# A change to a kernel

A Trainium2 kernel in Tile. Each change is traced through the code before it is run; then its result is given, and at the end why.

## The inputs

From the reference program:

~~~python
D_MODEL = 1024
BATCH = 1
SEQ = 512
DEPTH = 1
CHUNK = 64
Q_BLOCK = 128
EPS = 1e-6
D_FF = 2816
N_MOD = 9
GDN_HEADS = 4
GDN_DK = 128
GDN_DV = 128
CONV_K = 4
MLA_HEADS = 4
MLA_NOPE = 128
MLA_ROPE = 64
MLA_V = 128
MLA_Q_LORA = 384
MLA_KV_LORA = 256
ROPE_BASE = 10000.0
GDN_WIDTH = GDN_HEADS * GDN_DV
MLA_WIDTH = MLA_HEADS * MLA_V
MIX_WIDTH = GDN_WIDTH + MLA_WIDTH
IN_SPLITS = (GDN_HEADS * GDN_DK,
             GDN_HEADS * GDN_DK,
             GDN_WIDTH,
             GDN_WIDTH,
             GDN_HEADS,
             GDN_HEADS,
             MLA_Q_LORA,
             MLA_KV_LORA,
             MLA_ROPE)
N_IN = sum(IN_SPLITS)
IN_OFFSETS = tuple(int(o) for o in np.cumsum(IN_SPLITS)[:-1])
kernel_name = "hybrid_gdn_mla_macaron_adaln_block"
~~~

The reference program's inputs, by name, type and shape:

~~~text
x: float32 [1, 512, 1024]
c: float32 [1, 1024]
positions: int32 [1, 512]
w_ada: float32 [1, 1024, 9216]
b_ada: float32 [1, 9216]
ffn1_w_in: float32 [1, 1024, 5632]
ffn1_w_out: float32 [1, 2816, 1024]
w_in: float32 [1, 1024, 2760]
gdn_conv_w: float32 [1, 4, 1536]
gdn_a_log: float32 [1, 4]
gdn_dt_bias: float32 [1, 4]
gdn_norm_w: float32 [1, 128]
mla_q_norm_w: float32 [1, 384]
mla_w_uq: float32 [1, 384, 768]
mla_kv_norm_w: float32 [1, 256]
mla_w_ukv: float32 [1, 256, 1024]
qkn_q_nope: float32 [1, 128]
qkn_q_rope: float32 [1, 64]
qkn_k_nope: float32 [1, 128]
qkn_k_rope: float32 [1, 64]
mla_out_norm_w: float32 [1, 128]
w_out: float32 [1, 1024, 1024]
ffn2_w_in: float32 [1, 1024, 5632]
ffn2_w_out: float32 [1, 2816, 1024]
~~~

## The kernel

This version passes the check below. Parts that the changes do not touch are left out, as marked.

~~~python
import math
from contextlib import contextmanager
import numpy as np
import concourse.bass as bass
import concourse.tile as tile
from concourse import mybir
from concourse.masks import make_identity
from concourse._compat import with_exitstack
F32 = mybir.dt.float32
F32R = mybir.dt.float32r
I32 = mybir.dt.int32
AF = mybir.ActivationFunctionType
ALU = mybir.AluOpType
AX = mybir.AxisListType
P = 128
NT = 512
D = 1024
KT = D // P
NB = NT // P
DFF = 2816
FT = DFF // P
# ... lines 22 to 27 stand in the diff
        for g in list(gens):
            if next(g, "end") == "end":
                gens.remove(g)
class Side:
    def __init__(self, wide=1):
        self.todo, self.open, self.wide, self.at = [], [], wide, 0
    def add(self, *gens):
        self.todo.extend(gens)
    def step(self, n=1):
        for _ in range(n):
            while len(self.open) < self.wide and self.todo:
                self.open.append(self.todo.pop(0))
            if not self.open:
                return
            self.at %= len(self.open)
            if next(self.open[self.at], "end") == "end":
                self.open.pop(self.at)
            else:
                self.at += 1
# ... lines 47 to 49 left out
class Rates:
    def __init__(self, sides, rates):
        self.sides, self.rates, self.at = sides, rates, 0
    def step(self, n=1):
        self.at += n
        for side, r in zip(self.sides, self.rates):
            side.step(int(self.at * r + .01) - int((self.at - n) * r + .01))
class Block:
    def __init__(self, ctx, tc, ins, out):
        self.ctx, self.tc, self.nc, self.ins, self.out = ctx, tc, tc.nc, ins, out
        self.cp = ctx.enter_context(tc.tile_pool(name="cp", bufs=1))
        self.sp = ctx.enter_context(tc.tile_pool(name="sp", bufs=4))
        self.wp = ctx.enter_context(tc.tile_pool(name="wp", bufs=4))
        self.slots = ctx.enter_context(tc.tile_pool(name="slots", bufs=56))
        self.late = None
        self.psa = ctx.enter_context(tc.tile_pool(name="psa", bufs=3, space=bass.MemoryType.PSUM))
        self.psb = ctx.enter_context(tc.tile_pool(name="psb", bufs=5, space=bass.MemoryType.PSUM))
        self.n = 0
        self.mod = {}
        self.specs, self.ready = [], []
        self.tabled = None
    def name(self, s):
        self.n += 1
        return f"{s}{self.n}"
    def slot(self, dt=F32, s="s", late=False):
        pool = self.slots if not (late and self.late) else self.late
        return pool.tile([P, NT], dt, tag="slot", name=self.name(s))
    def const(self, shape, dt=F32, s="c"):
        n = self.name(s)
        return self.cp.tile(shape, dt, tag=n, name=n)
    def small(self, w, s="m", bufs=4):
        return self.sp.tile([P, w], F32, tag=f"{s}{w}", name=self.name(s), bufs=bufs)
    def acc(self):
        return self.psa.tile([P, NT], F32, tag="a", name=self.name("pa"))
    def aux(self):
        return self.psb.tile([P, NT], F32, tag="b", name=self.name("pb"))
    def load(self, dst, src):
        return self.nc.sync.dma_start(dst, src)
    @contextmanager
    def traced(self):
        every = self.nc.cur_bb.bb.instructions
        last, found = every[-1], []
        yield found
        found += every[next(k for k in reversed(range(len(every))) if every[k] is last) + 1:]
    def follow(self, ins, name):
        self.tc.add_manual_dep(ins, name, mybir.DependencyInfo(
            mybir.DependencyClass.NoSync, mybir.DependencyReason.DATA), reason="issue order")
    @contextmanager
    def in_order(self):
        with self.traced() as block:
            yield
        self.ends = {}
        for i in block:
            if i.engine in self.ends:
                self.follow(i, self.ends[i.engine])
            self.ends[i.engine] = i.name
    @contextmanager
    def matmuls_in_order(self, after=None):
# ... lines 108 to 117 left out
    def behind(self):
        ends = self.ends
        with self.traced() as block:
            yield
        for i in block:
            if i.engine in ends:
                self.follow(i, ends[i.engine])
    def table(self, *args, **kw):
        ins = self.nc.scalar.activation(*args, **kw).ins
        if self.tabled:
            self.follow(ins, self.tabled)
        self.tabled = ins.name
    def rsqrt(self, v, n, y=None, t=None):
        nc = self.nc
        y = self.small(n, "ry", bufs=6) if y is None else y
# ... lines 133 to 140 left out
        for _ in range(3):
# ... lines 142 to 145 left out
    def split_w(self, raw, hi, lo):
        self.nc.scalar.copy(hi, raw)
        self.nc.vector.tensor_tensor(out=lo, in0=raw, in1=hi.bitcast(F32), op=ALU.subtract)
    def w_tiles(self):
        t = lambda dt, tag: self.wp.tile([P, 8, P], dt, tag=tag, name=self.name(tag))
        return t(F32, "wr"), t(F32R, "wh"), t(F32R, "wl")
    def unit(self, src, kts=8):
        raw, hi, lo = self.w_tiles()
        self.load(raw[:, :kts, :], src.rearrange("(k p) f -> p k f", p=P))
        self.split_w(raw[:, :kts, :], hi[:, :kts, :], lo[:, :kts, :])
        return hi, lo
    def unit_wide(self, src):
        raw, hi, lo = self.w_tiles()
        self.load(raw.rearrange("p (k e) f -> p k (e f)", k=4), src.rearrange("(k p) f -> p k f", p=P))
        self.split_w(raw, hi, lo)
        half = lambda w, e: w.rearrange("p (k e) f -> p k e f", k=4)[:, :, e, :]
        return [(half(hi, e), half(lo, e)) for e in range(2)]
    def unit_krab(self):
        w = self.ins["w_in"][0]
        raw, hi, lo = self.w_tiles()
        self.nc.gpsimd.memset(raw[:, :, 72:], 0.0)
        self.load(raw[:, :, 0:64], w[:, 2696:2760].rearrange("(k p) f -> p k f", p=P))
        self.load(raw[:, :, 64:72], w[:, 2048:2056].rearrange("(k p) f -> p k f", p=P))
        self.split_w(raw, hi, lo)
        return hi, lo
# ... lines 171 to 184 stand in the diff
        self.specs.append(self.unit_krab)
        for c0 in (512, 0, 1024, 1536):
            for h in range(4):
                cols(w, c0 + h * P)
# ... lines 189 to 195 stand in the diff
    def next_unit(self, ahead=1):
        self.prefetch(1 + ahead)
        return self.ready.pop(0)
    def mm3(self, out, wh, wl, xh, xl, start, stop):
        mm = self.nc.tensor.matmul
        mm(out, wh, xh, start=start, stop=False)
        mm(out, wh, xl, start=False, stop=False)
        mm(out, wl, xh, start=False, stop=stop)
    def dense(self, p, unit, xs, ts=slice(0, NT), k0=0, k1=KT, last=KT - 1, off=0):
        hi, lo = unit
        for k in range(k0, k1):
            xh, xl = xs[k + off]
            self.mm3(p[:, ts], hi[:, k, :], lo[:, k, :], xh[:, ts], xl[:, ts], k + off == 0, k + off == last)
    def setup(self):
        nc, ins = self.nc, self.ins
        self.vecs = self.slot(s="vecs")[:, :P]
        self.load(self.vecs[72:80, :], ins["c"].rearrange("o (t p) -> (o t) p", p=P))
        self.load(self.vecs[0:72, :], ins["b_ada"].rearrange("o (t p) -> (o t) p", p=P))
        xd = ins["x"][0]
        self.xtok = [[self.slot(s="xt") for _ in range(2)] for _ in range(NB)]
        for b in range(NB):
            for j in range(2):
                self.load(self.xtok[b][j], xd[b * P:(b + 1) * P, j * NT:(j + 1) * NT])
        self.ident = self.const([P, P], s="ident")
        make_identity(nc, self.ident)
        self.ones = self.const([P, P], s="ones")
        nc.gpsimd.memset(self.ones, 1.0)
        self.mhalf = self.const([P, 16], s="mhalf")
        nc.gpsimd.memset(self.mhalf, -0.5)
        nc.scalar.activation(self.small(1, "warm"), self.ones[:, 0:1], AF.Silu)
    def phase0(self):
        nc = self.nc
        xall = self.const([P, KT, NT], s="xT")
        self.xT = [xall[:, t, :] for t in range(KT)]
        ss = self.const([P, 2 * NB], s="ss")
# ... lines 231 to 233 left out
        self.sc = self.const([P, 8], s="sc")
        nc.scalar.activation(self.sc, pv[:, 72:80], AF.Silu)
        self.vT = self.const([P, 72], s="vT")
        nc.vector.tensor_copy(self.vT, pv[:, :72])
        self.sel4 = self.const([P, 1], s="sel4")
# ... lines 239 to 244 left out
        tiles = [(b, j) for b in range(NB) for j in range(2)]
# ... lines 246 to 263 left out
        def weights(kt):
            raw, hi, lo = loads[kt][1]
# ... lines 266 to 282 left out
        hh, hl = self.h[0]
        nc.scalar.activation(hh, t, AF.Identity, scale=self.c2[:, 0:1], bias=self.c1[:, 0:1])
# ... lines 285 to 289 left out
        for kt in range(KT):
            (hi, lo), (xh, xl) = w, self.h[kt]
            more = kt + 1 < KT
            if kt + 2 < KT:
                loads.append(self.phase0_load(kt + 2))
            if kt == 0:
                for j in range(6):
                    nc.tensor.matmul(pu[j], hi[:, j, :], xh, start=True, stop=False)
                rb = self.spread_diag(dg, NB)
            for j in range(6):
# ... lines 300 to 303 left out
                if j == 2 and more:
                    columns(kt + 1, *cols)
                    self.modulate([kt + 1], slice(0, NT), rb, self.c2, self.c1)
                    if kt == 0:
                        w = weights(kt + 1)
                if kt > 0:
                    self.mm3(pu[j], hi[:, j, :], lo[:, j, :], xh, xl, False, kt == KT - 1)
                else:
                    nc.tensor.matmul(pu[j], hi[:, j, :], xl, start=False, stop=False)
                    nc.tensor.matmul(pu[j], lo[:, j, :], xh, start=False, stop=False)
        return pu
    def phase0_load(self, kt):
        a1, win = self.ins["w_ada"][0], self.ins["ffn1_w_in"][0]
        a = self.p0.tile([P, KT, 2, P], F32, tag="ar", name=self.name("ar"))
        w = self.w_tiles()
        def ada():
            for m in range(2):
                self.load(a[:, :, m, :], a1[:, m * D + kt * P:m * D + (kt + 1) * P].rearrange("(k p) n -> p k n", p=P))
        ada()
        self.loaded = self.load(w[0][:, :6, :].rearrange("p (m j) f -> p m (j f)", m=2),
                  win[kt * P:(kt + 1) * P, :].rearrange("p (m f) -> p m f", m=2)[:, :, :384])
        return a, w
    def phase0_cols(self, kt, a):
        nc = self.nc
        pg = self.aux()
        for q in range(4):
            for e in range(2):
                kc = 2 * q + e
                nc.tensor.matmul(pg[32 * q:32 * q + 32, :256], self.sc[:, kc:kc + 1].to_broadcast([P, 32]),
                                 a[:, kc], start=(e == 0), stop=(e == 1), tile_position=(0, 32 * q))
        sg = self.slot(s="sg")[:, :256]
        nc.scalar.copy(sg, pg[:, :256])
# ... lines 336 to 341 stand in the diff
        nc = self.nc
        n = r.shape[1]
        dg = self.slot(s="dg")
        for i in range(n):
            nc.vector.tensor_scalar(out=dg[:, i * P:(i + 1) * P], in0=self.ident, scalar1=r[:, i:i + 1], scalar2=None,
                                    op0=ALU.mult)
        return dg
    def spread_diag(self, dg, n):
# ... lines 350 to 352 left out
        rb = self.slot(s="rb")
        nc.scalar.copy(rb[:, :n * P], pr[:, :n * P])
        return rb
    def modulate(self, kts, ts, rb, scale, shift):
        nc = self.nc
        w = ts.stop - ts.start
        def low(kt, t):
            hh, hl = self.h[kt]
            nc.vector.scalar_tensor_tensor(out=hl[:, ts], in0=t[:, :w], scalar=shift[:, kt:kt + 1],
                                           in1=hh[:, ts].bitcast(F32), op0=ALU.add, op1=ALU.subtract)
        last = None
        for kt in kts:
            t = self.slot(s="hm")
            nc.vector.scalar_tensor_tensor(out=t[:, :w], in0=self.xT[kt][:, ts], scalar=scale[:, kt:kt + 1], in1=rb[:, :w],
                                           op0=ALU.mult, op1=ALU.mult)
            nc.scalar.activation(self.h[kt][0][:, ts], t[:, :w], AF.Identity, bias=shift[:, kt:kt + 1])
            if last:
                low(*last)
            last = (kt, t)
        low(*last)
    def square_in(self, t, ts, acc):
        nc = self.nc
        w = ts.stop - ts.start
        if t == 0:
            nc.scalar.activation(acc[:, ts], self.xT[t][:, ts], AF.Square)
            return
        sq = self.slot(s="sq")
# ... lines 380 to 394 stand in the diff
        with self.matmuls_in_order(self.last_mm):
# ... lines 396 to 402 stand in the diff
                    drain(nb)
                    self.prefetch(1)
        return ps
    def colsum(self, sq):
        nc = self.nc
        n = sq.shape[1] // P
        pc = self.aux()
# ... lines 410 to 417 left out
    def ada_rest(self, groups, late=False):
        nc = self.nc
        a1 = self.ins["w_ada"][0]
        waiting = None
        def pair(kc, o):
            src = a1[kc * P:(kc + 2) * P, o:o + NT]
            if late:
                a = [self.slot(s="ar") for _ in range(2)]
                for e in range(2):
                    self.load(a[e], src[e * P:(e + 1) * P])
                return a
            a = self.early.tile([P, 2, NT], F32, tag="ar", name=self.name("ar"), bufs=3)
            self.load(a, src.rearrange("(k p) n -> p k n", p=P))
            return [a[:, e] for e in range(2)]
        for g in groups:
            accs = []
            for c in range(4 * g, min(4 * g + 4, 14)):
                acc = self.slot(s="aa") if late else self.early.tile([P, NT], F32, tag="aa", name=self.name("aa"), bufs=6)
                for kc in range(0, KT, 2):
                    for e, a in enumerate(pair(kc, 2 * D + c * NT)):
                        sc = self.sc[:, kc + e:kc + e + 1]
                        if kc + e == 0:
                            nc.vector.tensor_scalar(out=acc, in0=a, scalar1=sc, scalar2=None, op0=ALU.mult)
                        else:
                            nc.vector.scalar_tensor_tensor(out=acc, in0=a, scalar=sc, in1=acc, op0=ALU.mult, op1=ALU.add)
                    yield
                    if waiting and kc in (2, 4):
                        if next(waiting, "end") == "end":
                            waiting = None
                accs.append(acc)
            waiting = self.ada_columns(g, accs)
        yield
        yield
        for _ in waiting:
            yield
            yield
    def ada_columns(self, g, accs):
# ... lines 455 to 467 left out
        src = pt.rearrange("p (s q) -> p s q", s=4)[:, :, 0:32 * n:32]
        bias = self.vT[:, 16 + 16 * g:16 + 16 * g + 4 * n].rearrange("p (q s) -> p s q", s=4)
        nc.vector.tensor_tensor(out=col.rearrange("p (q s) -> p s q", s=4), in0=src, in1=bias, op=ALU.add)
        for h in range(n // 2):
            j = 2 + 2 * g + h
            part = col[:, 8 * h:8 * h + 8]
# ... lines 474 to 478 left out
    def glu(self, pg, pu, late=False):
        nc = self.nc
        s = self.slot(s="sg")
        nc.scalar.activation(s, pg, AF.Silu)
        a = self.slot(s="af")
        nc.vector.tensor_tensor(out=a, in0=s, in1=pu, op=ALU.mult)
        ah, al = self.slot(F32R, "ah", late), self.slot(F32R, "al", late)
        nc.scalar.copy(ah, a)
        nc.vector.tensor_tensor(out=al, in0=a, in1=ah.bitcast(F32), op=ALU.subtract)
        return ah, al
    def proj(self, p=None):
        u = self.next_unit()
        p = p or self.acc()
        self.dense(p, u, self.h)
        return p
    def late_enter(self, n):
        self.late_pool = self.tc.tile_pool(name="late", bufs=n)
        self.late = self.late_pool.__enter__()
    def late_exit(self):
        self.late_pool.__exit__(None, None, None)
        self.late = None
    def ffn1(self):
        with self.tc.tile_pool(name="p0", bufs=3) as self.p0:
            with self.in_order():
                pu = self.phase0()
        self.late_pool = self.tc.tile_pool(name="early", bufs=4)
        self.early = self.late_pool.__enter__()
        with self.behind():
            act = [self.glu(pu[f], pu[3 + f]) for f in range(3)]
        side, consts = Side(), Side()
        side.add(self.ada_rest((0, 1)))
        consts.add(self.mixer_consts())
        def units(f0, f1):
            for f in range(f0, f1):
                ps = []
                for _ in range(2):
                    u, p = self.next_unit(), self.acc()
                    for k in (0, 4):
                        self.dense(p, u, self.h, k0=k, k1=k + 4)
                    side.step()
                    ps.append(p)
                side.step(1)
                consts.step()
                act.append(self.glu(*ps, f >= 17))
        with self.behind():
            units(3, 6)
        units(6, 17)
        side.flush()
        self.late_exit()
# ... lines 528 to 542 stand in the diff
                u = units[i] if units else self.next_unit()
                if fine:
                    self.dense(p, u, act, ts, 0, 4, FT - 1, k0)
                    yield
# ... lines 547 to 575 stand in the diff
            drain(parts(last + 1, ha, units))
            self.new_h()
            na = self.norm_half(0, accum, norm)
            for i, _ in enumerate(parts(last + 1, hb, units, True)):
                if i in (1, 3, 4):
                    next(na, None)
                if i % 2:
                    self.prefetch(i // 2 + 1)
            for i, _ in enumerate(parts(last, hb)):
                drain(na)
                self.prefetch(3)
        return self.norm_half(1, accum, norm)
    def store(self, t, blocks):
        nc = self.nc
        b0, n = blocks[0], len(blocks)
        p = self.aux()
        for i, b in enumerate(blocks):
            nc.tensor.transpose(p[:, i * P:(i + 1) * P], self.xT[t][:, b * P:(b + 1) * P], self.ident)
        o = self.slot(s="o")
        nc.scalar.copy(o[:, :n * P], p[:, :n * P])
# ... lines 596 to 609 stand in the diff
        nc, ins = self.nc, self.ins
        cw = self.slot(s="cw")[:57, :P]
        pos_i = self.slot(I32, s="posi")[:NB, :P]
        vb = self.const([P, 136], s="vb")
        with self.tc.issue_after(self.loaded.ins):
            self.load(cw[:48, :], ins["gdn_conv_w"][0].rearrange("j (t p) -> (j t) p", p=P))
            self.load(pos_i, ins["positions"].rearrange("o (b p) -> (o b) p", p=P))
            row = 48
            self.vcol = {}
            for name, n in (("mla_q_norm_w", 3), ("mla_kv_norm_w", 2), ("gdn_norm_w", 1), ("qkn_q_nope", 1),
                            ("qkn_k_nope", 1), ("mla_out_norm_w", 1)):
                self.load(cw[row:row + n, :], ins[name].rearrange("o (t p) -> (o t) p", p=P))
# ... lines 622 to 624 left out
            for name, n in (("gdn_a_log", 4), ("gdn_dt_bias", 4), ("qkn_q_rope", 64), ("qkn_k_rope", 64)):
                self.load(vb[:, o:o + n], ins[name][0].partition_broadcast(P))
# ... lines 627 to 631 left out
        self.cwT = self.const([P, 57], s="cwT")
# ... lines 633 to 638 left out
        pos = self.const([P, NB], s="pos")
# ... lines 640 to 652 left out
        for nm, gain, sc in (("q", self.gqr, 192.0 ** -0.5), ("k", self.gkr, 1.0)):
            both = self.slot(s="rope").rearrange("p (e b c) -> p e b c", e=2, b=NB)
            c, s = both[:, 0], both[:, 1]
            for j in range(2):
                gj = gain[:, 32 * j:32 * j + 32].unsqueeze(1).to_broadcast([P, NB, 32])
                go = gain[:, 32 - 32 * j:64 - 32 * j].unsqueeze(1).to_broadcast([P, NB, 32])
# ... lines 659 to 708 left out
        for _ in range(2):
# ... lines 710 to 741 left out
    def split(self, src, nm):
        nc = self.nc
        hi, lo = self.slot(F32R, nm + "h"), self.slot(F32R, nm + "l")
# ... lines 745 to 747 left out
    def mul(self, out, a, b, eng=None):
        (eng or self.nc.vector).tensor_tensor(out=out, in0=a, in1=b, op=ALU.mult)
# ... lines 750 to 756 left out
    def latents(self, nb):
# ... lines 758 to 762 left out
        ps = self.first_units(3, nb, 1, (6, 15, 14))
        def gather(ps):
            parts, acc = [], None
            for p in ps:
# ... lines 767 to 769 left out
                if acc is None:
                    acc = sq
# ... lines 772 to 775 left out
        qp, acc = gather(ps)
        ps = [pk]
# ... lines 778 to 780 left out
        kp, acc = gather(ps)
# ... lines 782 to 787 left out
    def lifts(self, lq, wq, lkv, wkv, s):
# ... lines 789 to 799 left out
        drain(gates)
    def up_weight(self, name, gain, kts, width):
# ... lines 802 to 809 left out
        for g in range(2):
            parts = []
            for kt in range(kts):
                hi, lo = self.slot(F32R, "uh"), self.slot(F32R, "ul")
# ... lines 814 to 823 left out
        ts = slice(b * P, (b + 1) * P)
        for kt, (wh, wl) in enumerate(ws):
# ... lines 826 to 828 left out
    def up(self, lat, ws, width):
        parts, r = lat
        out = [[None, None] for _ in range(NB)]
        for g in range(2):
            for b in range(NB):
                p = self.up_mm(parts, ws[g], width, b)
                t = self.slot(s="upo")
                self.nc.scalar.activation(t[:, :width], p[:, :width], AF.Copy, scale=r[:, b:b + 1])
                out[b][g] = t
                yield
        return out
    def up_kv(self, lat, ws, gen):
        nc = self.nc
        parts, r = lat
# ... lines 843 to 854 left out
    def gates(self):
# ... lines 856 to 858 left out
        t4 = lambda x: x.rearrange("p (b h) -> p b h", b=NB)
# ... lines 860 to 885 left out
        pg = self.aux()
# ... lines 887 to 893 left out
        self.eG, self.eD, self.gl = sm("eG"), sm("eD"), sm("gl")
# ... lines 895 to 928 left out
        nc.scalar.activation(a, p, AF.Copy, scale=wj(3))
# ... lines 930 to 955 left out
        self.kt = []
# ... lines 957 to 970 left out
    def by_pairs(self, dst, h, ed, kh, x):
        nc = self.nc
        pa = self.aux()
        for p in range(NB):
            ps = slice(p * P, (p + 1) * P)
            nc.tensor.matmul(pa[:, ps], kh[:, ps], x[:, ps], start=True, stop=True)
        for p in range(NB):
            ps = slice(p * P, (p + 1) * P)
# ... lines 979 to 982 left out
        self.at = [self.slot(s="at") for _ in range(NB)]
# ... lines 984 to 1032 left out
    def inverse(self, p):
# ... lines 1034 to 1036 left out
        at = self.at[p]
# ... lines 1038 to 1046 left out
        py = self.aux()
# ... lines 1048 to 1059 left out
        py, y = self.aux(), self.slot(s="Y")
# ... lines 1061 to 1083 left out
        py, y = self.aux(), self.slot(s="Y")
# ... lines 1085 to 1105 left out
        kt = self.kt[p]
# ... lines 1107 to 1127 left out
    def recur(self, p):
# ... lines 1129 to 1131 left out
        S, last = self.S, p == NB - 1
        ts = slice(p * P, (p + 1) * P)
# ... lines 1134 to 1178 left out
        on = self.head_scale(self.o[p], r)
# ... lines 1180 to 1185 left out
        ts = slice(p * P, (p + 1) * P)
# ... lines 1187 to 1199 left out
        on = self.slot(s="on")
# ... lines 1201 to 1208 left out
        self.nc.scalar.activation(t, pt, AF.Copy, scale=gain)
        return t
    def prep_q(self, q):
        nc = self.nc
        room = self.slot(s="sq3")
        s3, ve = room[:, :48], room[:, 48:80]
# ... lines 1215 to 1223 left out
        s3 = s3.rearrange("p (q e) -> p q e", e=3)
# ... lines 1225 to 1307 left out
    def attend(self, i, g, v):
        nc = self.nc
        n = (i + 1) * P
        ts = slice(i * P, (i + 1) * P)
        heads = (2 * g, 2 * g + 1)
        ps = [self.aux() for _ in heads]
# ... lines 1314 to 1330 left out
        both = 2 * n <= NT
        pT = []
        for e in range(2):
            if e == 0 or not both:
                pt = self.aux()
            at = e * n if both else 0
# ... lines 1337 to 1364 left out
        on = self.head_scale(self.ao[h], r)
# ... lines 1366 to 1372 left out
        nc.scalar.activation(mh, pt, AF.Copy, scale=gain)
        nc.vector.scalar_tensor_tensor(out=ml, in0=pt, scalar=gain, in1=mh.bitcast(F32), op0=ALU.mult, op1=ALU.subtract)
    def mixer(self, nb):
# ... lines 1376 to 1381 left out
        self.ao, self.al, self.left, self.mixed = [None] * 4, [None] * 4, [NB] * 2, [None] * 8
# ... lines 1383 to 1434 left out
        accum = self.slot(s="na")
# ... lines 1436 to 1443 left out
        while self.wk[1] is None or deltas.open or deltas.todo:
            chain.step(2)
            deltas.step()
            rest.step(4)
            if not rest.open and not rest.todo:
                fill.step(1)
        def loosely(side, n):
# ... lines 1451 to 1457 stand in the diff
            for p in range(NB):
                while self.wk[p] is None:
                    loosely(chain, 1)
                for _ in self.recur(p):
                    loosely(chain, 2)
                    loosely(rest, 4)
                    if not rest.open and not rest.todo:
# ... lines 1465 to 1468 left out
                if p == 1:
                    def half():
                        while len(gated.todo) + len(gated.open) > 2:
                            yield
                        yield from self.out_half(0, accum)
                    fill.add(half())
            while rest.open or rest.todo:
                loosely(rest, 1)
# ... lines 1477 to 1486 stand in the diff
            if t % 2 == 0:
                u = self.next_unit(ahead=1)
            p = self.acc()
            for k in range(4):
                self.dense(p, u[t % 2], self.mixed[4:], k0=k, k1=k + 1, last=3)
                if k < 3:
                    yield
            nc.vector.scalar_tensor_tensor(out=self.xT[t], in0=p, scalar=self.mod[5][:, t:t + 1], in1=self.xT[t],
                                           op0=ALU.mult, op1=ALU.add)
            yield
    def out_half(self, half, accum, na=None):
        nc = self.nc
        ts = slice(half * HALF, half * HALF + HALF)
        if half == 0:
            self.wide = []
        for t in range(KT):
            if half == 0 and t % 2 == 0:
                self.wide.append(self.next_unit(ahead=1 if t < 6 else 0))
            if half == 1 and t > 0 and t % 2 == 0:
                self.prefetch(t // 2)
            p = self.acc()
            self.dense(p, self.wide[t // 2][t % 2], self.mixed, ts, k1=4, last=3)
            yield
            nc.vector.scalar_tensor_tensor(out=self.xT[t][:, ts], in0=p[:, ts], scalar=self.mod[5][:, t:t + 1],
                                           in1=self.xT[t][:, ts], op0=ALU.mult, op1=ALU.add)
            self.square_in(t, ts, accum)
            if na and t in (1, 2, 5):
                next(na, None)
@with_exitstack
def tile_block(ctx, tc, ins, out):
    k = Block(ctx, tc, ins, out)
    k.plan_units()
    k.setup()
# ... lines 1520 to 1527 stand in the diff
def kernel(**inputs):
    import numpy as _np
    import concourse.bacc as _bacc
    from concourse.bass_utils import run_bass_kernel_spmd as _run
    nc = _bacc.Bacc("TRN2", target_bir_lowering=False, num_devices=1)
    arrays, ins = {}, {}
    for name in _INS:
        a = _np.ascontiguousarray(inputs[name])
        arrays[f"in_{name}"] = a
        ins[name] = nc.dram_tensor(f"in_{name}", a.shape, mybir.dt.from_np(a.dtype), kind="ExternalInput").ap()
    out = nc.dram_tensor("out_x", (1, NT, D), F32, kind="ExternalOutput").ap()
    with tile.TileContext(nc) as tc:
        tile_block(tc, ins, out)
    r = _run(nc, [arrays], core_ids=[0])
    return r.results[0]["out_x"]
~~~

## The check

Each version is built for the chip and then run in the instruction-level simulator with its race detector on. The run must end, and the outputs must be finite and agree with the reference within bounds. A version can fail by a data race, a semaphore race, a deadlock, NaN or inf, wrong values, a read of memory that it has not written, or a refusal by the build. The simulator fills memory that was never written with NaN and refuses most reads of bytes that still belong to an earlier tile. Tile gives a tile its slot at its first write; tiles of one tag take their slots in the order in which the code first writes them, while other ready work may be reordered; a deadlock over slots is found when the kernel is built.

## Change 1, to the kernel above

~~~diff
--- before.py
+++ after.py
@@ -22,6 +22,8 @@
 EPS = 1e-6
 HALF = NT // 2
 KPARTS = ((0, 8), (8, 8), (16, 6))
+PLAIN = 3
+STEPS = {0: "up0", 1: "up1", 3: "s2", 4: "s3", 6: "s1", 9: "s4", 12: "gate1"}
 def drain(*gens):
     gens = list(gens)
     while gens:
@@ -171,14 +173,15 @@
     def plan_units(self):
         ins = self.ins
         cols = lambda w, c: self.specs.append(lambda: self.unit(w[:, c:c + P]))
-        def ffn(w1, w2, first, ts):
-            for f in range(first, FT):
+        def up(w1, f0, f1):
+            for f in range(f0, f1):
                 cols(w1, f * P)
                 cols(w1, DFF + f * P)
-            for t in ts:
-                for k0, n in KPARTS:
-                    self.specs.append(lambda k0=k0, n=n, t=t: self.unit(w2[k0 * P:(k0 + n) * P, t * P:(t + 1) * P], n))
-        ffn(ins["ffn1_w_in"][0], ins["ffn1_w_out"][0], 3, [*range(KT), KT - 2])
+        up(ins["ffn1_w_in"][0], 3, FT)
+        w2 = ins["ffn1_w_out"][0]
+        for t in (*range(KT), KT - 2):
+            for k0, n in KPARTS:
+                self.specs.append(lambda k0=k0, n=n, t=t: self.unit(w2[k0 * P:(k0 + n) * P, t * P:(t + 1) * P], n))
         w = ins["w_in"][0]
         for c in (2056, 2184, 2312, 2440, 2568):
             cols(w, c)
@@ -189,7 +192,7 @@
         for r in (4, 0):
             for t in range(0, KT, 2):
                 self.specs.append(lambda r=r, t=t: self.unit_wide(ins["w_out"][0][r * P:(r + 4) * P, t * P:(t + 2) * P]))
-        ffn(ins["ffn2_w_in"][0], ins["ffn2_w_out"][0], 0, range(KT))
+        up(ins["ffn2_w_in"][0], 0, PLAIN)
     def prefetch(self, n):
         while len(self.ready) < n and self.specs:
             self.ready.append(self.specs.pop(0)())
@@ -336,6 +339,32 @@
         return sg, pg
     def new_h(self):
         self.h = [(self.slot(F32R, "hh"), self.slot(F32R, "hl")) for _ in range(KT)]
+    def new_forms(self):
+        self.tm = [self.slot(s="tm") for _ in range(KT)]
+        self.B = [[self.slot(F32R, "hb") for _ in range(2)] for _ in range(KT)]
+    def modulate_forms(self, kts, ts, rb, scale, shift):
+        nc = self.nc
+        for kt in kts:
+            t, b = self.tm[kt][:, ts], self.B[kt][ts.start // HALF]
+            nc.vector.scalar_tensor_tensor(out=t, in0=self.xT[kt][:, ts], scalar=scale[:, kt:kt + 1], in1=rb[:, :HALF],
+                                           op0=ALU.mult, op1=ALU.mult)
+            nc.scalar.activation(b[:, :HALF], t, AF.Identity, bias=shift[:, kt:kt + 1])
+        for kt in kts:
+            t, b = self.tm[kt][:, ts], self.B[kt][ts.start // HALF]
+            nc.vector.scalar_tensor_tensor(out=b[:, HALF:], in0=t, scalar=shift[:, kt:kt + 1],
+                                           in1=b[:, :HALF].bitcast(F32), op0=ALU.add, op1=ALU.subtract)
+    def mm_both(self, out, w, b, start, stop):
+        hi, lo = w
+        mm = self.nc.tensor.matmul
+        kw = dict(skip_group_check=True)
+        mm(out, hi, b[:, :HALF], start=start, stop=False, **kw)
+        mm(out, hi, b[:, HALF:], start=False, stop=False, **kw)
+        mm(out, lo, b[:, :HALF], start=False, stop=stop, **kw)
+    def dense_half(self, p, unit, half, k0, k1):
+        hi, lo = unit
+        ts = slice(half * HALF, half * HALF + HALF)
+        for k in range(k0, k1):
+            self.mm_both(p[:, ts], (hi[:, k, :], lo[:, k, :]), self.B[k][half], k == 0, k == KT - 1)
     def rstd_diag(self, v):
         return self.diag(self.rms_cols(v, v.shape[1], D))
     def diag(self, r):
@@ -380,15 +409,15 @@
         nc.scalar.activation(sq[:, :w], self.xT[t][:, ts], AF.Square)
         eng = nc.gpsimd if w < NT and ts.start == 0 else nc.vector
         eng.tensor_tensor(out=acc[:, ts], in0=acc[:, ts], in1=sq[:, :w], op=ALU.add)
-    def norm_half(self, half, acc, j):
+    def norm_half(self, half, acc, j, forms=False):
         ts = slice(half * HALF, half * HALF + HALF)
         dg = self.rstd_diag(self.colsum(acc[:, ts]))
         yield
         rb = self.spread_diag(dg, HALF // P)
         for k in range(0, KT, 2):
-            self.modulate(range(k, k + 2), ts, rb, self.mod[j + 1], self.mod[j])
-            yield
-    def first_units(self, n, nb, lead, marks):
+            (self.modulate_forms if forms else self.modulate)(range(k, k + 2), ts, rb, self.mod[j + 1], self.mod[j])
+            yield
+    def first_units(self, n, nb, lead, marks, forms=False):
         units = [self.next_unit(ahead=0) for _ in range(n)]
         ps = [self.acc() for _ in range(n)]
         first = [(kt, i) for kt in range(KT) for i in range(lead)] + [(kt, i) for i in range(lead, n) for kt in range(KT)]
@@ -396,7 +425,10 @@
             for half in range(2):
                 ts = slice(half * HALF, half * HALF + HALF)
                 for at, (kt, i) in enumerate([(kt, i) for kt in range(KT) for i in range(n)] if half else first):
-                    self.dense(ps[i], units[i], self.h, ts, kt, kt + 1)
+                    if forms:
+                        self.dense_half(ps[i], units[i], half, kt, kt + 1)
+                    else:
+                        self.dense(ps[i], units[i], self.h, ts, kt, kt + 1)
                     if half == 0 and at in marks:
                         next(nb, None)
                 if half == 0:
@@ -528,15 +560,14 @@
         self.late_enter(12)
         units(17, FT)
         return act
-    def down(self, act, gate, norm=None):
-        nc = self.nc
-        accum = self.slot(s="na") if norm else None
+    def down(self, act, gate, norm):
+        nc = self.nc
+        accum = self.slot(s="na")
         full, ha, hb = slice(0, NT), slice(0, HALF), slice(HALF, NT)
         def finish(t, ts, p):
             nc.vector.scalar_tensor_tensor(out=self.xT[t][:, ts], in0=p[:, ts], scalar=gate[:, t:t + 1],
                                            in1=self.xT[t][:, ts], op0=ALU.mult, op1=ALU.add)
-            if norm:
-                self.square_in(t, ts, accum)
+            self.square_in(t, ts, accum)
         def parts(t, ts, units=None, fine=False):
             p = self.acc()
             for i, (k0, n) in enumerate(KPARTS):
@@ -547,29 +578,15 @@
                 self.dense(p, u, act, ts, 4 if fine else 0, n, FT - 1, k0)
                 yield
             finish(t, ts, p)
-        last = KT - 2 if norm else KT - 1
+        last = KT - 2
         side = Side()
-        if norm:
-            side.add(self.ada_rest((2, 3), True))
+        side.add(self.ada_rest((2, 3), True))
         for t in range(last):
-            if norm and t == 1:
+            if t == 1:
                 self.masks()
             for i, _ in enumerate(parts(t, full)):
                 side.step((2, 1, 2)[i])
-                if not norm and i == 1 and t > 0:
-                    self.store(t - 1, range(NB))
         side.flush()
-        if not norm:
-            t = KT - 1
-            units = [self.next_unit(ahead=0) for _ in KPARTS]
-            for i, _ in enumerate(parts(t, ha, units)):
-                if i == 1:
-                    self.store(t - 1, range(NB))
-            for i, _ in enumerate(parts(t, hb, units)):
-                if i == 1:
-                    self.store(t, range(2))
-            self.store(t, range(2, 4))
-            return None
         drain(parts(last, ha))
         units = [self.next_unit(ahead=0) for _ in KPARTS]
         with self.matmuls_in_order():
@@ -596,14 +613,220 @@
         self.load(self.out[0][b0 * P:(b0 + n) * P, t * P:(t + 1) * P].rearrange("(b p) n -> p b n", p=P),
                   o[:, :n * P].rearrange("p (b n) -> p b n", b=n))
     def ffn2(self, nb):
-        act = []
-        ps = self.first_units(3, nb, 2, (7, 18, 15))
-        act.append(self.glu(ps[0], ps[1]))
-        act.append(self.glu(ps[2], self.proj(self.aux())))
-        for f in range(2, FT):
-            pg = self.proj()
-            act.append(self.glu(pg, self.proj(), f >= 17))
-        self.down(act, self.mod[8])
+        with self.tc.tile_pool(name="ws", bufs=1) as self.ws:
+            ps = self.first_units(PLAIN, nb, 2, (7, 18, 15), True)
+            with self.in_order():
+                self.ffn2_rest(ps)
+    def glu_forms(self, k, which):
+        nc, v = self.nc, self.nc.vector
+        a, b = self.tm[k], self.tm[k + 4]
+        lo, hi = slice(0, HALF), slice(HALF, NT)
+        shift = self.mod[6][:, k + 4:k + 5]
+        if which == 0:
+            self.tv[k] = t = self.slot(s="tv")
+            nc.gpsimd.tensor_tensor(out=t[:, lo], in0=a[:, lo], in1=a[:, hi], op=ALU.subtract)
+            v.scalar_tensor_tensor(out=t[:, hi], in0=b[:, hi], scalar=shift, in1=t[:, lo], op0=ALU.add, op1=ALU.add)
+            names = ("t1", "t2")
+        else:
+            old, t = self.tv[k], self.slot(s="tv")
+            v.scalar_tensor_tensor(out=t[:, lo], in0=b[:, hi], scalar=self.dsh[:, k:k + 1], in1=a[:, hi], op0=ALU.add,
+                                   op1=ALU.subtract)
+            v.scalar_tensor_tensor(out=t[:, hi], in0=b[:, lo], scalar=shift, in1=old[:, hi], op0=ALU.add,
+                                   op1=ALU.subtract, reverse1=True)
+            names = ("t3", "t4")
+        for name, part, eng in zip(names, (lo, hi), (nc.gpsimd, nc.vector) if which == 0 else (nc.vector, nc.gpsimd)):
+            f = self.slot(F32R, "hf")
+            self.T[name].append(f)
+            nc.scalar.copy(f[:, lo], t[:, part])
+            eng.tensor_tensor(out=f[:, hi], in0=t[:, part], in1=f[:, lo].bitcast(F32), op=ALU.subtract)
+    def pair_tasks(self, f, base, add):
+        nc, v, w = self.nc, self.nc.vector, self.ins["ffn2_w_in"][0]
+        r = {}
+        flat = lambda t: t.rearrange("p k f -> p (k f)")
+        A, B = slice(0, NT), slice(NT, 2 * NT)
+        def tiles(names, tags, dt, bufs):
+            for n, tag in zip(names, tags):
+                r[n] = self.ws.tile([P, 2 * NT], dt, tag=tag, name=self.name(tag), bufs=bufs)
+        def load():
+            for n, c in (("g", f * P), ("u", DFF + f * P)):
+                t = self.wp.tile([P, 8, P], F32, tag="wr", name=self.name("wr"))
+                self.load(t, w[:, c:c + P].rearrange("(k p) f -> p k f", p=P))
+                r[n] = flat(t)
+        def sums():
+            tiles(("x", "y"), ("sx", "sy"), F32, 1)
+            v.tensor_tensor(out=r["y"][:, A], in0=r["g"][:, A], in1=r["g"][:, B], op=ALU.add)
+            nc.gpsimd.tensor_tensor(out=r["x"][:, A], in0=r["u"][:, A], in1=r["g"][:, A], op=ALU.add)
+        def sums2():
+            v.scalar_tensor_tensor(out=r["x"][:, B], in0=r["y"][:, A], scalar=-1.0, in1=r["u"][:, A], op0=ALU.mult,
+                                   op1=ALU.subtract)
+            nc.gpsimd.tensor_tensor(out=r["y"][:, B], in0=r["u"][:, B], in1=r["x"][:, B], op=ALU.subtract)
+        def hi(name, src, part=slice(0, 2 * NT)):
+            def go():
+                if name == "g1":
+                    r["g1h"], r["g1l"] = self.slot(F32R, "gh"), self.slot(F32R, "gl")
+                elif name == "y":
+                    tiles(("yh", "yl"), ("yh", "yl"), F32R, 2)
+                else:
+                    for e in "hl":
+                        r[name + e] = flat(self.wp.tile([P, 8, P], F32R, tag="w" + e, name=self.name("w" + e)))
+                nc.scalar.copy(r[name + "h"], r[src][:, part])
+            return go
+        def lo(name, src, part=slice(0, 2 * NT)):
+            def go():
+                v.tensor_tensor(out=r[name + "l"], in0=r[src][:, part], in1=r[name + "h"].bitcast(F32), op=ALU.subtract)
+            return go
+        def early_copy(name, part):
+            def go():
+                if name not in r:
+                    r[name] = self.slot(s=name)
+                nc.scalar.copy(r[name][:, part], r["A"][:, :HALF])
+            return go
+        L, H = slice(0, HALF), slice(HALF, NT)
+        def both():
+            r["cc"] = self.slot(s="cc")
+            v.tensor_tensor(out=r["cc"], in0=r["xp"], in1=r["BC"], op=ALU.add)
+        def gate0():
+            v.tensor_tensor(out=r["uc"][:, H], in0=r["uc"][:, L], in1=r["BC"][:, H], op=ALU.add)
+            nc.scalar.activation(r["uc"][:, H], r["uc"][:, H], AF.Silu, scale=-1.0)
+        def gate1():
+            nc.scalar.activation(r["cc"][:, H], r["cc"][:, H], AF.Silu, scale=-1.0)
+        def act1():
+            v.tensor_tensor(out=r["cc"][:, H], in0=r["cc"][:, H], in1=r["A"][:, :HALF], op=ALU.mult)
+        def act0():
+            v.tensor_tensor(out=r["cc"][:, L], in0=r["cc"][:, L], in1=r["uc"][:, H], op=ALU.mult)
+            r["ah"] = self.slot(F32R, "ah")
+            nc.scalar.copy(r["ah"], r["cc"])
+        def act_low():
+            al = self.slot(F32R, "al")
+            v.tensor_tensor(out=al, in0=r["cc"], in1=r["ah"].bitcast(F32), op=ALU.subtract)
+            self.act.append((r["ah"], al))
+        for at, go in ((-13, load), (-8, sums), (-5, sums2), (-6, hi("u", "u")), (-4, lo("u", "u")), (-4, hi("x", "x")),
+                       (-3, lo("x", "x")), (-3, hi("y", "y")), (-2, lo("y", "y")), (-1, hi("g1", "g", B)),
+                       (0, lo("g1", "g", B)), (1, early_copy("xp", L)), (4, early_copy("uc", L)), (7, early_copy("xp", H)),
+                       (8, both), (9, gate1), (11, act1), (13, gate0), (15, act0), (16, act_low)):
+            add(base + at, go)
+        return r
+    def product(self, r, what):
+        if "A" not in r:
+            r["A"], r["BC"] = self.aux(), self.aux()
+        L, H = slice(0, HALF), slice(HALF, NT)
+        b = lambda k0, e: [self.B[k][e] for k in range(k0, k0 + 4)]
+        out, w, part, xs, start, stop = {
+            "up0": (r["A"][:, L], "u", 0, b(0, 0), True, False), "up1": (r["BC"][:, L], "u", 1, b(4, 0), True, True),
+            "s2": (r["A"][:, L], "x", 1, self.T["t2"], False, False), "s3": (r["BC"][:, H], "x", 0, self.T["t3"], True, False),
+            "s1": (r["A"][:, L], "y", 0, self.T["t1"], False, False), "s4": (r["A"][:, L], "y", 1, b(4, 1), False, True),
+            "gate1": (r["BC"][:, H], "g1", 0, self.T["t4"], False, True)}[what]
+        for k in range(4):
+            c = slice(part * NT + k * P, part * NT + k * P + P)
+            self.mm_both(out, (r[w + "h"][:, c], r[w + "l"][:, c]), xs[k], start and k == 0, stop and k == 3)
+    def ffn2_rest(self, ps):
+        nc = self.nc
+        self.act, self.tv = [], [None] * 4
+        self.T = {n: [] for n in ("t1", "t2", "t3", "t4")}
+        sh = self.mod[6]
+        self.dsh = self.const([P, 4], s="dsh")
+        nc.vector.tensor_tensor(out=self.dsh, in0=sh[:, 4:8], in1=sh[:, 0:4], op=ALU.subtract)
+        tasks = {}
+        add = lambda at, go: tasks.setdefault(at, []).append(go)
+        n = FT - PLAIN
+        pairs = [self.pair_tasks(PLAIN + j, 7 * j, add) for j in range(n)]
+        def tick(to):
+            for at in sorted(t for t in tasks if t <= to):
+                for go in tasks.pop(at):
+                    go()
+        tick(-13)
+        forms = [lambda k=k, e=e: self.glu_forms(k, e) for e in range(2) for k in range(4)]
+        self.act.append(self.glu(ps[0], ps[1]))
+        prev, at = ps[2], -12
+        for i in range(3, 2 * PLAIN):
+            p, u = self.acc(), self.next_unit(ahead=1 if i + 1 < 2 * PLAIN else 0)
+            for half in range(2):
+                for k in (0, 4):
+                    self.dense_half(p, u, half, k, k + 4)
+                    if forms:
+                        forms.pop(0)()
+                    tick(at)
+                    at += 1
+            if i % 2:
+                self.act.append(self.glu(prev, p))
+            prev = p
+        w2 = self.ins["ffn2_w_out"][0]
+        gate = self.mod[8]
+        def unit(t, k0, m):
+            return self.unit(w2[k0 * P:(k0 + m) * P, t * P:(t + 1) * P], m)
+        def finish(t, ts, p):
+            nc.vector.scalar_tensor_tensor(out=self.xT[t][:, ts], in0=p[:, ts], scalar=gate[:, t:t + 1],
+                                           in1=self.xT[t][:, ts], op0=ALU.mult, op1=ALU.add)
+        def down(k0, m, held):
+            full = slice(0, NT)
+            units = [unit(t, k0, m) for t in range(2)]
+            yield
+            acts = self.act[k0:k0 + m]
+            for t in range(KT):
+                if t + 2 < KT:
+                    units.append(unit(t + 2, k0, m))
+                if t == KT - 2:
+                    for go in held:
+                        go()
+                p = self.acc()
+                self.dense(p, units[t], acts, full, 0, m, m - 1)
+                finish(t, full, p)
+        ends = {KPARTS[c][0] + KPARTS[c][1] - 1 - PLAIN: KPARTS[c] for c in range(2)}
+        stop = 7 * (n - 1)
+        waiting = None
+        for s in range(0, stop + 13):
+            i = (s - 12) // 7
+            if (s - 12) % 7 == 0 and i in ends:
+                at = 7 * (i + 4) - 13
+                held = [go for go in tasks.get(at, []) if go.__name__ == "load"]
+                tasks[at] = [go for go in tasks.get(at, []) if go not in held]
+                waiting = down(*ends[i], held)
+                next(waiting)
+            tick(s)
+            if waiting and (s - 17) % 7 == 0:
+                drain(waiting)
+                waiting = None
+            for j in range(n):
+                if s - 7 * j in STEPS:
+                    self.product(pairs[j], STEPS[s - 7 * j])
+            if s == stop + 3:
+                k0, m = KPARTS[2]
+                units = [unit(t, k0, m) for t in range(2)]
+                accs = [self.acc() for _ in range(3)]
+                open_ = lambda t, a, b: self.dense(accs[t], units[t], self.act[k0:], slice(0, NT), a, b, m - 1)
+            if s == stop + 7:
+                open_(0, 0, 4)
+                units.append(unit(2, k0, m))
+            if s == stop + 10:
+                open_(1, 0, 2)
+        tick(stop + 13)
+        open_(1, 2, 4)
+        open_(2, 0, 4)
+        tick(stop + 16)
+        units.append(unit(3, k0, m))
+        full = slice(0, NT)
+        for t in range(KT):
+            if t < 3:
+                p = accs[t]
+                open_(t, 4, 6)
+            elif t < KT - 1:
+                p = self.acc()
+                self.dense(p, units[t], self.act[k0:], full, 0, m, m - 1)
+            if 4 <= t + 2 < KT and t >= 2:
+                units.append(unit(t + 2, k0, m))
+            if t < KT - 1:
+                finish(t, full, p)
+            if t > 0:
+                self.store(t - 1, range(NB))
+        t = KT - 1
+        p = self.acc()
+        for half in range(2):
+            ts = slice(half * HALF, half * HALF + HALF)
+            self.dense(p, units[t], self.act[k0:], ts, 0, m, m - 1)
+            finish(t, ts, p)
+            if half:
+                self.store(t, range(2))
+        self.store(t, range(2, 4))
     def bc(self, col, n, w=P):
         return col.unsqueeze(2).to_broadcast([col.shape[0], n, w])
     def mixer_consts(self):
@@ -1451,7 +1674,7 @@
             with self.traced() as block:
                 side.step(n)
             self.loose.update(i.name for i in block)
-        na = self.norm_half(0, accum, 6)
+        na = self.norm_half(0, accum, 6, True)
         self.mixed[:4] = [(self.slot(F32R, "mh"), self.slot(F32R, "ml")) for _ in range(4)]
         with self.matmuls_in_order():
             gated = Side(wide=NB)
@@ -1477,10 +1700,10 @@
             fill.step(4)
             gated.flush()
             fill.flush()
-            self.new_h()
+            self.new_forms()
             drain(self.out_half(1, accum, na))
             drain(na)
-        return self.norm_half(1, accum, 6)
+        return self.norm_half(1, accum, 6, True)
     def out_attended(self):
         nc = self.nc
         for t in range(KT):
@@ -1520,8 +1743,8 @@
     act = k.ffn1()
     nb = k.down(act, k.mod[2], 3)
     nb = k.mixer(nb)
+    k.late_exit()
     k.ffn2(nb)
-    k.late_exit()
 _INS = ['x', 'c', 'positions', 'w_ada', 'b_ada', 'ffn1_w_in', 'ffn1_w_out', 'w_in', 'gdn_conv_w', 'gdn_a_log',
         'gdn_dt_bias', 'gdn_norm_w', 'mla_q_norm_w', 'mla_w_uq', 'mla_kv_norm_w', 'mla_w_ukv', 'qkn_q_nope',
         'qkn_q_rope', 'qkn_k_nope', 'qkn_k_rope', 'mla_out_norm_w', 'w_out', 'ffn2_w_in', 'ffn2_w_out']
~~~

### Trace

1. The diff in order.
- Constants `PLAIN=3`, `STEPS`.
- `plan_units` keeps six ffn2 units only.
- New `new_forms`, `modulate_forms`, `mm_both`, `dense_half` use tag `slot` and half banks.
- `norm_half` and `first_units` get `forms`.
- `down` loses its no-norm branch.
- `ffn2` opens pool `ws` (tags sx, sy, yh, yl) and runs `ffn2_rest` under `in_order`.
- The mixer calls `new_forms`.
- `late_exit` moves before `ffn2`.

2. Is the algebra right? Write h1, h2 for the K halves and L, H for the token halves. `glu_forms(k,0)` gives t1=h1L-h1H (the shift cancels) and t2=b_hi+shift+t1=h2H+t1. `glu_forms(k,1)` gives t3=b_hi+(sh[k+4]-sh[k])-a_hi=h2H-h1H. With `reverse1=True` it also gives t4=t2-h2L. The weights are yA=gA+gB, xA=uA+gA, xB=-(gA+gB)-uA, yB=uB-xB.
- A after up0, s2, s1, s4: the uA terms are h1L-t2+h2H=h1H, uB gives h2H, and gA and gB cancel. This is up H.
- P1+s2+s1+s3: uA cancels, gA gives -h1H, gB gives -h2H. This is minus gate H, and `scale=-1.0` restores the sign.
- P1+s2+s3+gB·t4: minus h1L for gA, minus h2L for gB. This is minus gate L.
- xp L + BC L = uA·h1L+uB·h2L, up L.

All four blocks agree.

3. Are the partial sums copied at the right moments? `tick(s)` precedes the products of s. xp L at +1 sees only up0 (+0). uc L at +4 sees s2 (+3). xp H at +7 sees s1 (+6). `both` at +8 has s3 (+4) and not gate1 (+12). `act1` at +11 follows s4 (+9), and `gate0` at +13 follows gate1. The order is as needed.

4. Do starts destroy sums in a shared bank? In BC, up1 finishes at k=3 before s3 starts at +4. The Trainium skill's PSUM page says a start clears bits of the whole 2 KiB bank, not data. BC L needs no more accumulation, and gate1 with start=False finds the H bits set by s3. A has one start. In `dense_half` half 0 is complete before half 1 starts, both in `first_units` and in `for half in range(2)`. The mid-group reads are synchronised reads, which that page allows, and Tile tracks banks.

5. Are new reads written first? `new_forms()` stands before `drain(self.out_half(1, accum, na))`, whose `na` does the first modulate. B[k][1] is written by `drain(nb)` before half 1. `dsh` is written before the forms. T fills at ticks -12..-5, eight calls. STEPS products start at 0.

6. Do the plain units count out? There are six specs: three in `first_units`, then i=3,4,5. `ps` is g0,u0,g1; i=3 is u1, i=4 g2, i=5 u2, so act has three entries. The at counter runs -12..-1, then s=0. Pairs: n=19, stop=126.

7. PSUM slots: pair j holds A for offsets 0..11 and BC for 1..13. With spacing 7, at most four of five `b` banks are live. Tag `a` has three: the plain accumulators are freed by `glu`, and `down` and the last chunk rotate three.

8. The `wr` slots (4): load at 7j-13, u is last read at 7j-4, g at 7j. When pair j loads, pair j-2's g ended at 7j-14, so four are live exactly. At s=40 the first `down` adds raws: P6g, P7g, P7u are live, one slot remains, and the two units pass through it, since each split frees it. Pair 8's load (43) is `held` to t=6, where P7g, the raw of unit 7, P8g and P8u make four.

9. Can `wh` deadlock under `in_order`? u lives -6..+1, x lives -4..+4. At s=40 u6 and x6 are live, plus two down units, four. At tick(43) u7h needs a fifth. It waits on up1 of pair 6, traced later on PE. That matmul needs only u6, B and a free `b` bank (BC4 ended at 41), nothing behind the stalled scalar copy, so it goes on. At tick(45) x7h waits with x6, u7, unit0, unit1 held. Dense t=0 needs only unit0 and acts 0..7 (act 7's low part is made at 44), so it frees the slot.

10. Continue in the drain: x6, u7, x7 hold three, leaving one slot for units. unit2h waits for dense t=1, which needs unit1 alone. unit3h waits for dense t=2, which needs unit2lo; Vector order is unit2lo, finish t0, unit3lo, finish t1. Dense t=3 needs finish t0, which is ahead of unit3lo. Middle and last trips repeat this. For `wl`, x7l comes only at 46, so two slots serve the units. No cycle forms. The second `down` at s=96 has the same residue 5, pair 16's load is at 99, and act 15 is ready at 100 before the drain at 101.

11. Tail: at 129 the units 0,1 join x18, and unit 2 comes at 133, where act 19 (128) is ready for `open_(0,0,4)`. `tick(stop+16)` completes act 21 before `open_(t,4,6)`. Units 4..7 are appended at t=2..5, each after an earlier unit's last matmul. Stores cover t=0..6, then t=7 in two halves.

12. Tag `slot`, 56: steady B 12 (B[0..3][1] die) plus T 16 is 28. At 43: acts 0..6 14, pair 4's ah, cc, uc 3, pair 5's g1h, g1l, xp, uc, cc 5, pair 6's 3, which gives 53. At 44 it is 52. In the plain phase B16+tm8+tv4+T8+acts 4, plus 3 new, gives 43. It fits.

13. `ws`: sx, sy 4096 each, yh, yl 4096×2 each, 24576 bytes, exactly the twelve late slots of 2048 just released. sx and sy with one buffer: the next write at 7j-1 follows the last reads at 7j-3 and 7j-2. yh with two: pair j+2 writes at 7j+11 after s4 at 7j+9. `dsh` adds 32 bytes a partition; the full total cannot be formed from the printed lines.

14. Operand legality: GpSimd instructions touch only SBUF. Each Vector op has at most one PSUM tensor (`BC`, `A`). Matmul operands are F32R tiles written as F32R. Whether the builder takes `reverse1` and `skip_group_check` cannot be seen; the Trainium skill does not say.

15. Residual: chunks add `gate*p` into xT separately, which is linear, and the forms read `tm`, not the changed xT. The Winograd sums cost some rounding, but the hi/lo split is kept for every operand.

16. Weighing: no fault was found. The riskiest access is x7h at tick(45) with all four `wh` slots held; it is closed by `self.dense(p, units[t], acts, full, 0, m, m - 1)` at t=0, which needs nothing behind that copy. What remains is precision and unseen space. The forecast is that the version will pass.

Verdict before the run: it passes the check (chance of passing: 85 in 100).

### Result

The version passed the check. It also gave the right result on a Trainium2 chip.

## Why change 1 passed

A near version deadlocked:

~~~text
DeadlockException: Deadlock detected!
Tile yh1416_7052 (needed by I-7054, InstTensorCopy from kernel.py::672) is waiting for a slot of tag 'yh' of pool 'ws' (bufs=1); all of that tag's slots are held by yh1396_6952.
Tile wr1429_7112 (needed by I-7113, InstDMACopy from kernel.py::89) is waiting for a slot of tag 'wr' of pool 'wp' (bufs=4); all of that tag's slots are held by wr1388_6895, wr1411_7015, wr1412_7017, wr1428_7110.
If the tiles on a line above must be live at the same time, raise bufs= for their tag or give some of them another tag.
  line 1762, in kernel: with tile.TileContext(nc) as tc:
~~~

From that version to this one:

~~~diff
--- before.py
+++ after.py
@@ -645,7 +645,7 @@
         flat = lambda t: t.rearrange("p k f -> p (k f)")
         A, B = slice(0, NT), slice(NT, 2 * NT)
-        def tiles(names, pool, tags, dt):
+        def tiles(names, tags, dt, bufs):
             for n, tag in zip(names, tags):
-                r[n] = pool.tile([P, 2 * NT], dt, tag=tag, name=self.name(tag))
+                r[n] = self.ws.tile([P, 2 * NT], dt, tag=tag, name=self.name(tag), bufs=bufs)
         def load():
             for n, c in (("g", f * P), ("u", DFF + f * P)):
@@ -654,5 +654,5 @@
                 r[n] = flat(t)
         def sums():
-            tiles(("x", "y"), self.ws, ("sx", "sy"), F32)
+            tiles(("x", "y"), ("sx", "sy"), F32, 1)
             v.tensor_tensor(out=r["y"][:, A], in0=r["g"][:, A], in1=r["g"][:, B], op=ALU.add)
             nc.gpsimd.tensor_tensor(out=r["x"][:, A], in0=r["u"][:, A], in1=r["g"][:, A], op=ALU.add)
@@ -666,5 +666,5 @@
                     r["g1h"], r["g1l"] = self.slot(F32R, "gh"), self.slot(F32R, "gl")
                 elif name == "y":
-                    tiles(("yh", "yl"), self.ws, ("yh", "yl"), F32R)
+                    tiles(("yh", "yl"), ("yh", "yl"), F32R, 2)
                 else:
                     for e in "hl":
~~~

The place that decided the case is the `yh` tile across neighbouring pairs. `hi("y", "y")` of pair j+1 runs at 7j+4. Pair j's `yh` is still needed by `s1` at 7j+6 and `s4` at 7j+9, so two are live. `tiles(("yh", "yl"), ("yh", "yl"), F32R, 2)` gives each tag two slots, and pair j+2's copy at 7j+11 comes after `s4` of pair j.

The near version took `yh` and `yl` from `ws` with its single buffer. Its message has `yh1416_7052` waiting while `yh1396_6952` holds the only slot. The cycle is likely this: the new copy, on the scalar engine, waits for `s4` to release the old tile. `s4` adds into bank `A`, whose earlier sum `early_copy("xp", H)` must read first, at 7j+7. That read is also a scalar copy, and `in_order` keeps it behind the stalled one. The `wr` line is likely a consequence: stalled splits keep raw weights from being released.

`sx` and `sy` can stay at one buffer, since their last reads, at 7j-3 and 7j-2, are traced before the next write at 7j-1. The deciding rule, slots held until their last reader under a forced issue order, comes from the code and the message.

The trace in hindsight. The forecast was right. Step 13 decided the case that the near version failed: `yh` with two slots, next write at 7j+11 after `s4` at 7j+9. It did not show why one slot would lock, because the scalar read of `A` at 7j+7 that gates `s4` was never tied to the copy at 7j+4. Step 16 named `x7h` and the `wh` slots instead, a real risk that steps 9 and 10 close correctly. The pass settles step 14's doubt over `reverse1` and `skip_group_check`, step 13's unformed space total, and step 15's rounding for the tested inputs. The space total rested on left-out lines.

To carry over. When a software-pipelined loop is traced under a forced per-engine order, count for each tag how many tiles are live when the next is first written. Where that write must wait, check that the matmul releasing the slot needs no copy queued behind the stalled one, including a copy that must read a partial sum first.
